# A transformer stack: WKV recurrence, differential attention, NSA with retention, MLP

A Trainium2 kernel in Tile, and a series of changes to it. Each change is traced through the code, then its result is given.

The kernel computes its layers over 256 tokens of width 2048. `dense` streams each weight in pairs of 128-row slabs, splits it into a high and a low float32r part, as the activations already are, and accumulates three matmuls per slab and token half in two `pa` banks. In the first layer, generators for group preparation, products, the recurrence and finishing are interleaved by `merge`, which fixes the order in which the code issues them, while `hook` and `pop` slip small steps between the dense matmuls. Most working tiles are in single-slot or double-slot pools and share tags across phases; all short PSUM results go through `mbank`, four slots of one bank each under tag `m`. The scheduler derives the semaphores from the tile accesses, and a tag's slot passes on once every access of its previous tile is done.

## The inputs

The reference program's inputs, by name, type and shape:

~~~text
x: float32 [1, 256, 2048]
a_mu_proj: float32 [1, 4, 2048]
a_mu_lora: float32 [1, 2, 2048]
a_w_in: float32 [1, 4, 2048, 2048]
a_w0: float32 [1, 2048]
a_w1: float32 [1, 2048, 96]
a_w2: float32 [1, 96, 2048]
a_a0: float32 [1, 2048]
a_a1: float32 [1, 2048, 96]
a_a2: float32 [1, 96, 2048]
a_k_k: float32 [1, 2048]
a_k_a: float32 [1, 2048]
a_r_k: float32 [1, 32, 64]
a_gn_g: float32 [1, 2048]
a_gn_b: float32 [1, 2048]
a_w_out: float32 [1, 2048, 2048]
w_k_shared: float32 [2048, 2048]
w_v_shared: float32 [2048, 2048]
b_w_qg: float32 [1, 2048, 4096]
b_lambda: float32 [1, 4, 128]
b_subln_g: float32 [1, 256]
b_w_out: float32 [1, 2048, 2048]
ln_g: float32 [2, 2048]
ln_b: float32 [2, 2048]
norm_mix_pre_2: float32 [1, 2048]
w_in_2: float32 [1, 2048, 6680]
cmp_pe_k_2: float32 [1, 32, 128]
cmp_w1_k_2: float32 [1, 4096, 128]
cmp_b1_k_2: float32 [1, 128]
cmp_w2_k_2: float32 [1, 128, 128]
cmp_pe_v_2: float32 [1, 32, 128]
cmp_w1_v_2: float32 [1, 4096, 128]
cmp_b1_v_2: float32 [1, 128]
cmp_w2_v_2: float32 [1, 128, 128]
t5_bias_2: float32 [32, 8]
w_out_2: float32 [1, 2048, 2048]
norm_mix_post_2: float32 [1, 2048]
norm_mlp_pre_2: float32 [1, 2048]
w_up_2: float32 [1, 2048, 8192]
w_down_2: float32 [1, 8192, 2048]
norm_mlp_post_2: float32 [1, 2048]
~~~

## The kernel

This version passes the check below. Parts that the changes do not touch are left out, as marked.

~~~python
import math
from contextlib import ExitStack
import numpy as np
import concourse.bass as bass
import concourse.tile as tile
from concourse import mybir
F32 = mybir.dt.float32
FR = mybir.dt.float32r
AF = mybir.ActivationFunctionType
OP = mybir.AluOpType
AX = mybir.AxisListType.X
PS = bass.MemoryType.PSUM
DRAM = bass.MemoryType.DRAM
D = 2048
T = 256
KT = 16
ALPHA = 4.0 ** 0.25
LN_EPS = 1e-5
GN_EPS = 64e-5
RMS_EPS = 1e-6
LAM_INIT = 0.8 - 0.6 * math.exp(-0.3)
MASKED = -1e30
PLAN = 230.0
SP = ((0.35, 0.55), (0.2, 0.8), (0.6, 0.8))
SLOW = 4.0
AHEAD = 2
LAG = 10
def const_tables():
    c = {}
    p = np.arange(128)
    c["ident"] = np.eye(128, dtype=np.float32)
    same = (p[:, None] // 64) == (p[None, :] // 64)
    incl = same & (p[:, None] <= p[None, :])
    excl = same & (p[:, None] < p[None, :])
    c["tri"] = np.concatenate([incl, excl], 1).astype(np.float32)
    s, t = p[:, None] % 64, np.arange(64)[None, :]
    c["mask_a"] = np.concatenate([s <= t, s < t, s <= t], 1).astype(np.float32)
    r = p[:, None] % 64
    c["off"] = (r // 16 > t // 16).astype(np.float32)
    c["bdiag"] = same.astype(np.float32)
    c["id16"] = np.broadcast_to(np.eye(16, dtype=np.float32).reshape(1, 256), (128, 256))
    k = np.arange(256)
    dist = []
    for tt, hi in ((0, 128), (1, 256)):
        q = tt * 128 + p
        d = np.abs(q[:, None] - k[None, :hi]).astype(np.float64)
        dist.append(np.where(k[None, :hi] // 64 <= q[:, None] // 64, d, 1e32))
    c["dist"] = np.concatenate(dist, 1).astype(np.float32)
    inv = 10000.0 ** (-np.arange(0, 256, 2, dtype=np.float64) / 256)
    inv = inv.astype(np.float32).astype(np.float64)
    ang = (np.arange(256, dtype=np.float64)[:, None] * inv[None, :]).astype(np.float32).astype(np.float64)
    c["cos"] = np.cos(ang).reshape(2, 128, 128).transpose(1, 0, 2).reshape(128, 256).astype(np.float32)
    c["sin"] = np.sin(ang).reshape(2, 128, 128).transpose(1, 0, 2).reshape(128, 256).astype(np.float32)
    dec_r = []
    for h in range(4):
        lg = math.log(1.0 - 2.0 ** (-5.0 - h))
        m, q = p[:, None].astype(np.float64), np.arange(256)[None, :]
        full = np.where(q >= m, np.exp(np.maximum(q - m, 0) * lg), 0.0) / 16.0
        dec_r.append(np.concatenate([full, full[:, :128]], 1))
    c["ret"] = np.concatenate(dec_r, 1).astype(np.float32)
    c["v31"] = (p >= 31).astype(np.float32)[:, None]
    off, parts = {}, []
    n = 0
    for name, a in c.items():
        off[name] = (n, a.shape[1])
        parts.append(a)
        n += a.shape[1]
    pack = np.ascontiguousarray(np.concatenate(parts, 1), dtype=np.float32)
    rel = 255 - np.arange(384)
    nn = np.maximum(rel, 0)
    nf = np.maximum(nn, 1).astype(np.float32)
    large = 16 + (np.log(nf / np.float32(16)) / np.float32(np.log(128 / 16)) * np.float32(16)).astype(np.int32)
    large = np.minimum(large, 31)
    bucket = np.where(nn < 16, nn, large)
    onehot = np.zeros((33, 384), np.float32)
    onehot[bucket, np.arange(384)] = 1.0
    onehot[:, rel < 0] = 0.0
    onehot[32, rel < 0] = 1.0
    return pack, off, onehot
_PACK, _OFF, _ONEHOT = const_tables()
def body(tc, I, out, dbg=None, stop=99):
    nc = tc.nc
    V, S, G, PE = nc.vector, nc.scalar, nc.gpsimd, nc.tensor
    dbg = dbg or {}
    with ExitStack() as ctx:
        cst = ctx.enter_context(tc.tile_pool(name="cst", bufs=1))
        wr = ctx.enter_context(tc.tile_pool(name="wr", bufs=4))
        hl = ctx.enter_context(tc.tile_pool(name="hl", bufs=4))
        xp = ctx.enter_context(tc.tile_pool(name="xp", bufs=1))
        res = ctx.enter_context(tc.tile_pool(name="res", bufs=1))
        sm = ctx.enter_context(tc.tile_pool(name="sm", bufs=2))
        pa = ctx.enter_context(tc.tile_pool(name="pa", bufs=4, space=PS))
        pm = ctx.enter_context(tc.tile_pool(name="pm", bufs=4, space=PS))
        dr = ctx.enter_context(tc.tile_pool(name="dr", bufs=2, space=DRAM))
        def mbank(*dims):
            t = pm.tile([128, 512], F32, tag="m", name="m")
            if dims:
                n = int(np.prod(dims))
                names = "abcd"[:len(dims)]
                return t[:, :n].rearrange(
                    f"p ({' '.join(names)}) -> p {' '.join(names)}", **{k: v for k, v in zip(names, dims)})
            return t
        def dump(name, src):
            if name in dbg:
                G.dma_start(dbg[name], src)
        def const(name, pool=cst, eng=None):
            o, n = _OFF[name]
            t = pool.tile([128, n], F32, tag="c_" + name, name="c_" + name)
            (eng or S).dma_start(t, I["consts"][:, o:o + n])
            return t
        def load(pool, name, src, shape, eng=None, **kw):
            t = pool.tile(shape, F32, tag=name, name=name, **kw)
            (eng or S).dma_start(t, src)
            return t
        def bc_rows(src, n):
            return bass.AP(tensor=src.tensor, offset=src.offset, ap=[[0, 128], [1, n]])
        cst.tile([128, 40], F32, name="fill")
        sm.tile([128, 112], F32, tag="fill", name="fill", bufs=1)
        mhalf = cst.tile([128, 1], F32, name="mhalf")
        V.memset(mhalf, -0.5)
        warm = cst.tile([128, 1], F32, name="warm")
        S.copy(warm, mhalf)
        lnc = cst.tile([128, 15, KT], F32, name="lnc")
        def rpow(dst, src, n):
            G.tensor_tensor(dst, src, mhalf.to_broadcast([128, n]), op=OP.pow)
        def transpose(dst, src, n=128):
            PE.transpose(dst, src, ident[:n, :n])
        class HL:
            def __init__(self, n=4):
                self.h = [None] * n
                self.l = [None] * n
            def alloc(self, g, pool=None, tag="x"):
                self.h[g] = (pool or xp).tile([128, 4, T], FR, tag=f"{tag}h{g % 4}", name="xh")
                self.l[g] = (pool or xp).tile([128, 4, T], FR, tag=f"{tag}l{g % 4}", name="xl")
        def split_from(hlx, g, ks, ts, src):
            h, l = hlx.h[g][:, ks, ts], hlx.l[g][:, ks, ts]
            S.copy(h, src)
            V.tensor_sub(l, src, h.bitcast(F32))
        def tok_to_hl(hlx, g, src, tts=(0, 1)):
            if hlx.h[g] is None:
                hlx.alloc(g)
            for tt in tts:
                p = mbank(4, 128)
                for i in range(4):
                    transpose(p[:, i], src[:, tt, 128 * i:128 * i + 128])
                split_from(hlx, g, slice(0, 4), slice(128 * tt, 128 * tt + 128), p)
        soon, side = [], []
        def pop():
            q = soon or side
            if q:
                q.pop(0)()
        def stepped(steps):
            def go():
                if next(steps, "end") is None:
                    side.insert(0, go)
            return go
        def in_turn(gens):
            live, waiting = [], list(gens)
            while live or waiting:
                if waiting:
                    live.append(waiting.pop(0))
                live = [g for g in live if next(g, "end") is None]
                if live or waiting:
                    yield
        def flush():
            while soon or side:
                pop()
        def dense(hlx, w, n=512, ks=None, hook=None):
            acc = [pa.tile([128, 512], F32, tag="acc", name="acc") for _ in range(2)]
            ks = ks or list(range(KT))
            for q in range(0, len(ks), 2):
                raw = wr.tile([128, 2, 512], F32, tag="raw", name="raw")
                r = raw[:, :, :n]
                nc.sync.dma_start(r, w[:, ks[q]:ks[q] + 2, :])
                for i in range(2):
                    wh = hl.tile([128, 512], FR, tag="wh", name="wh")[:, :n]
                    wl = hl.tile([128, 512], FR, tag="wl", name="wl")[:, :n]
                    S.copy(wh, r[:, i])
                    V.tensor_sub(wl, r[:, i], wh.bitcast(F32))
                    k = ks[q + i]
                    g, kk = divmod(k, 4)
                    first, last = q + i == 0, q + i == len(ks) - 1
                    for tt in range(2):
                        sl = slice(128 * tt, 128 * tt + 128)
                        a, b = hlx.h[g][:, kk, sl], hlx.l[g][:, kk, sl]
                        o = acc[tt][:, :n]
                        PE.matmul(o, a, wh, start=first, stop=False)
                        PE.matmul(o, a, wl, start=False, stop=False)
                        PE.matmul(o, b, wh, start=False, stop=last)
                    if hook:
                        hook()
                pop()
            return [a[:, :n] for a in acc]
        def norm_between(hlo, w, evac, finish, hlx, src, gain, offset, w_next, wp):
            def tr(g, tt):
                def go(acc):
# ... lines 197 to 199 left out
                    y = wp.tile([128, 4, 128], F32, tag="y", name="y", bufs=3)
# ... lines 201 to 210 left out
            def first(acc):
                evac(0, 3, acc[0])
                finish(0)
# ... lines 214 to 217 left out
            store = [wp.tile([128, 2, 512], FR, tag=f"lw{i}", name="lw", bufs=1) for i in range(LAG)]
# ... lines 219 to 224 left out
        def residual_ln(res_block, dst):
            stats = sm.tile([128, 2, 4, 6], F32, tag="st", name="st", bufs=1)
            def evac(tt, j, acc):
                d = dst[:, tt, 512 * j:512 * j + 512]
                V.scalar_tensor_tensor(d, res_block(tt, j), ALPHA, acc, op0=OP.mult, op1=OP.add)
                V.bn_stats(stats[:, tt, j], d)
            def finish(tt):
                mv = sm.tile([128, 2], F32, tag="mv", name="mv")
                rs = sm.tile([128, 1], F32, tag="rs", name="rs")
# ... lines 234 to 240 left out
        def gain_rows(dst, gain, offset, after=None):
            for j in range(4):
                for tt in range(2):
                    def piece(j=j, tt=tt):
                        d = dst[:, tt, 512 * j:512 * j + 512]
                        E = (G, V)[j % 2]
# ... lines 247 to 251 left out
        def rows_of(tiles, src):
            n = D // len(tiles)
            for i, t in enumerate(tiles):
                G.dma_start(t, bc_rows(src[n * i:n * i + n], n))
            return [t[:, 512 * i:512 * i + 512] for t in tiles for i in range(n // 512)]
        def pairs(t):
            n = int(np.prod(t.shape[1:]))
            names = "abcd"[:len(t.shape) - 1]
            f = t.rearrange(f"p {' '.join(names)} -> p ({' '.join(names)})") if len(names) > 1 else t
            return [f[:, 1024 * i:1024 * i + 1024].rearrange("p (a n) -> p a n", a=2) for i in range(n // 1024)]
        def lag_block(hlx, w, store, hooks, place=0):
            lag = min(LAG, len(store) + 2)
            acc = [pa.tile([128, 512], F32, tag="acc", name="acc") for _ in range(2)]
            parts = {}
            def products(tt, k):
                g, kk = divmod(k, 4)
                sl = slice(128 * tt, 128 * tt + 128)
                a, b = hlx.h[g][:, kk, sl], hlx.l[g][:, kk, sl]
                wh, wl = parts[k]
                PE.matmul(acc[tt], a, wh, start=k == 0, stop=False)
                PE.matmul(acc[tt], a, wl, start=False, stop=False)
                PE.matmul(acc[tt], b, wh, start=False, stop=k == KT - 1)
            for step in range(KT + lag):
# ... lines 275 to 277 left out
                if step < KT:
                    if step % 2 == 0:
                        raw = wr.tile([128, 2, 512], F32, tag="raw", name="raw")
# ... lines 281 to 285 left out
                    else:
                        wh = hl.tile([128, 512], FR, tag="wh", name="wh")
                        wl = hl.tile([128, 512], FR, tag="wl", name="wl")
# ... lines 289 to 297 left out
        vo = res.tile([128, 2, D], F32, tag="r1", name="vo")
        def stop_here(n):
            return stop <= n
        ho = HL()
        with ExitStack() as actx:
            ap1 = actx.enter_context(tc.tile_pool(name="ap1", bufs=1))
            ap2 = actx.enter_context(tc.tile_pool(name="ap2", bufs=2))
            da = actx.enter_context(tc.tile_pool(name="da", bufs=1, space=DRAM))
            muP = lnc[:, 6:12]
            xg, xxg = [], []
            for g in range(4):
                if g % 2 == 0:
                    x2g = ap1.tile([128, 2, 4, T], F32, tag=f"AT{g // 2}", name="xg")
                xg.append(x2g[:, g % 2])
                if g == 0:
                    nc.sync.dma_start(xg[0][:, 0:2], I["xT"][:, 0:2])
                    nc.sync.dma_start(lnc, I["lnc"])
                    S.dma_start(xg[0][:, 2:4], I["xT"][:, 2:4])
                else:
                    S.dma_start(xg[g], I["xT"][:, 4 * g:4 * g + 4])
            ident = const("ident")
            for g in range(4):
                xx = ap2.tile([128, 4, T], F32, tag=("ZR", "KBt")[g // 2], name="xxg", bufs=(3, 2)[g // 2])
                xxg.append(xx)
                E = G if g else V
                for i in range(0, 4, 2):
                    E.tensor_sub(xx[:, i:i + 2, 1:], xg[g][:, i:i + 2, :T - 1], xg[g][:, i:i + 2, 1:])
                    E.tensor_scalar(xx[:, i:i + 2, 0:1], xg[g][:, i:i + 2, 0:1], -1.0, None, op0=OP.mult)
            turns = [0]
            def mix_place():
                turns[0] += 1
                tag = ("ms", "M", "Y", "sig", "Ei")[turns[0] % 5]
                return ap1.tile([128, 2, T], F32, tag=tag, name="ms")
            def mix(dst, x, xx, which, k):
                V.scalar_tensor_tensor(dst, xx, muP[:, which, k:k + 1], x, op0=OP.mult, op1=OP.add)
            def mix_pair(which, q):
                ms = mix_place()
                g, h = divmod(q, 2)
                for i in range(2):
                    mix(ms[:, i], xg[g][:, 2 * h + i], xxg[g][:, 2 * h + i], which, 2 * q + i)
                return ms
            def mixed(which, ahead=8):
                hx = HL()
                def pair(q):
                    if q % 2 == 0:
                        hx.alloc(q // 2)
                    split_from(hx, q // 2, slice(2 * (q % 2), 2 * (q % 2) + 2), slice(0, T), mix_pair(which, q))
                left = list(range(ahead, 8))
                calls = [0]
                def hook():
                    calls[0] += 1
                    if left and calls[0] % 2:
                        pair(left.pop(0))
                for q in range(ahead):
                    pair(q)
                return hx, hook
            def mixed_again(which):
                hx = HL()
                for q in range(8):
                    xt = ap2.tile([128, 2, T], F32, tag="k0", name="xt")
                    S.dma_start(xt, I["xT"][:, 2 * q:2 * q + 2])
                    xx = ap1.tile([128, 2, T], F32, tag="xx", name="xx")
                    V.tensor_sub(xx[:, :, 1:], xt[:, :, :T - 1], xt[:, :, 1:])
                    V.tensor_scalar(xx[:, :, 0:1], xt[:, :, 0:1], -1.0, None, op0=OP.mult)
                    if q % 2 == 0:
                        hx.alloc(q // 2)
                    ms = ap1.tile([128, 2, T], F32, tag="ms", name="ms")
                    for i in range(2):
                        mix(ms[:, i], xt[:, i], xx[:, i], which, 2 * q + i)
                    split_from(hx, q // 2, slice(2 * (q % 2), 2 * (q % 2) + 2), slice(0, T), ms)
                return hx
            rkd = [da.tile([128, 3, 4, T], F32, name=f"rkd{j}") for j in range(4)]
            hx, ahead = mixed(0, AHEAD)
            def r_block(j, hook=None):
                acc = dense(hx, I["w_r"][j], hook=hook)
                rT = ap1.tile([128, 4, T], F32, tag="E", name="rT")
                def turn(tt, e):
                    p = mbank(4, 128)
                    for i in range(4):
                        transpose(p[:, i], e[:, 128 * i:128 * i + 128])
                    V.tensor_copy(rT[:, :, 128 * tt:128 * tt + 128], p)
                    if tt:
                        G.dma_start(rkd[j][:, 0], rT)
                        dump(f"rT{j}", rT)
                for tt in range(2):
                    e = ap2.tile([128, 512], F32, tag="k0", name="ev")
                    S.copy(e, acc[tt])
                    soon.append(lambda tt=tt, e=e: turn(tt, e))
            hw = ap1.tile([97, T], F32, name="hw")
            ha = ap1.tile([96, T], F32, name="ha")
            V.memset(hw[96:97], 1.0)
            pt = [mbank(256), mbank(256)]
            def low_rank(q, li):
                w1 = ap1.tile([128, 2, 128], F32, tag="pr", name="lw1")
                S.dma_start(w1, I[("w1", "a1")[li]][:, 2 * q:2 * q + 2])
                wp = ap1.tile([128, 2, 2, 128], FR, tag=("f", "tha")[li], name="lwp")
# ... lines 394 to 396 left out
                mh = ap2.tile([128, 2, T], FR, tag="k1", name="mh")
                ml = ap2.tile([128, 2, T], FR, tag="yb", name="ml")
# ... lines 399 to 403 left out
            def low_rank_end():
                S.activation(hw[:96], pt[0][:96], AF.Tanh)
                S.copy(ha, pt[1][:96])
                dump("hw", hw)
                dump("ha", ha)
            r_block(0, ahead)
            for q in range(8):
                for li in range(2):
# ... lines 412 to 416 left out
            a0h = ap1.tile([128, KT], F32, name="a0h")
            kah = ap1.tile([128, KT], F32, name="kah")
            kab = ap1.tile([128, KT], F32, name="kab")
            V.tensor_scalar(a0h, lnc[:, 12], 0.5, None, op0=OP.mult)
            V.tensor_scalar(kah, lnc[:, 13], 0.5, None, op0=OP.mult)
            V.tensor_scalar(kab, kah, -1.0, 1.0, op0=OP.mult, op1=OP.add)
            rkm = ap1.tile([128, KT + 24, 2], F32, name="rkm")[:, :KT]
            V.memset(rkm, 0.0)
            V.tensor_copy(rkm[0:64, :, 0], lnc[0:64, 14])
            V.tensor_copy(rkm[64:128, :, 1], lnc[64:128, 14])
            hx, _ = mixed(1)
            def k_block(j):
                acc = dense(hx, I["w_k"][j])
                kkb = ap1.tile([128, 512], F32, tag="xx", name="kkb")
                S.dma_start(kkb, bc_rows(I["k_k"][512 * j:512 * j + 512], 512))
                kT = ap1.tile([128, 4, T], F32, tag="E", name="kT")
                kkT = ap1.tile([128, 4, T], F32, tag="KB", name="kkT")
                def turn(tt, w, src, dst, cp):
                    p = mbank(4, 128)
                    for i in range(4):
                        transpose(p[:, i], src[:, 128 * i:128 * i + 128])
                    cp(dst[:, :, 128 * tt:128 * tt + 128], p)
                    if tt:
                        G.dma_start(rkd[j][:, w], dst)
                later = []
                for tt in range(2):
                    k0 = ap2.tile([128, 8, 64], F32, tag="k0", name="k0")
                    k1 = ap2.tile([128, 512], F32, tag="k1", name="k1")
                    k0f = k0.rearrange("p a n -> p (a n)")
                    V.tensor_mul(k0f, acc[tt], kkb)
                    S.copy(k1, acc[tt])
                    sq = ap1.tile([128, 8, 64], F32, tag="sq8", name="sq8")
                    S.activation(sq, k0, AF.Square)
                    ss = sm.tile([128, 8], F32, tag="ss", name="ss")
                    V.reduce_sum(ss, sq, axis=AX)
                    V.tensor_scalar(ss, ss, 1e-24, None, op0=OP.max)
                    rpow(ss, ss, 8)
                    G.tensor_mul(k0, k0, ss[:, :, None].to_broadcast([128, 8, 64]))
                    soon.append(lambda tt=tt, k1=k1: turn(tt, 1, k1, kT, S.copy))
                    later.append(lambda tt=tt, k0f=k0f: turn(tt, 2, k0f, kkT, V.tensor_copy))
                soon.extend(later)
            for j in range(4):
                k_block(j)
            hx, _ = mixed(2)
            vs = []
            def v_block(j, hook):
                acc = dense(hx, I["w_v"][j], hook=hook)
                for tt in range(2):
                    S.copy(vo[:, tt, 512 * j:512 * j + 512], acc[tt])
                vs.append(j)
            tables = load(ap1, "tables", I["consts"][:, _OFF["mask_a"][0]:_OFF["id16"][0]], [128, 384])
            off, bdiag = tables[:, 192:256], tables[:, 256:384]
            mask_a = bass.AP(tensor=tables.tensor, offset=tables.offset,
                             ap=[list(tables.ap[0]), [0, 2], [64, 2], [1, 128]])
            id16 = load(ap1, "id16", I["consts"][0:64, _OFF["id16"][0]:_OFF["id16"][0] + 256], [64, 256])
            tri = ap1.tile([128, 256], FR, name="tri")
            trif = ap1.tile([128, 256], F32, tag="pr", name="trif")
            S.dma_start(trif, I["consts"][:, _OFF["tri"][0]:_OFF["mask_a"][0]])
            S.copy(tri, trif)
            d2s = [da.tile([2, 16, 4160], F32, name=f"d2_{i}") for i in range(2)]
            zt = ap1.tile([128, 1040], F32, tag="AT0", name="zt")
            G.memset(zt, 0.0)
            for d2 in d2s:
                G.dma_start(bass.AP(tensor=d2.tensor, offset=d2.offset, ap=[[1040, 128], [1, 1040]]), zt)
            zc, rc = (slice(64, 128), slice(0, 64)), (slice(0, 64), slice(64, 128))
            def wkv_prepare(gi, W):
                c0 = 2 * gi
                u = slice(2 * (gi % 2), 2 * (gi % 2) + 2)
                cols = slice(256 * gi, 256 * gi + 256)
                rkl = load(ap2, "rkl", rkd[gi // 2][:, :, u], [128, 3, 2, T], S)
                rj, kg, kkg = rkl[:, 0], rkl[:, 1], rkl[:, 2]
                w2 = load(ap2, "w2", I["w2"][:, :, cols], [97, 2, 256], S)
                zp = mbank(2, 256)
                for tt in range(2):
                    PE.matmul(zp[:, tt], hw[:, 128 * tt:128 * tt + 128], w2[:, 0], start=True, stop=True)
                sl = ap1.tile([128, 2, 256], FR, tag="tha", name="sl")
                sig = ap1.tile([128, 2, 256], F32, name="sig")
                S.activation(sig, zp, AF.Tanh, scale=0.5)
                V.tensor_scalar(sig, sig, 0.5, 0.5, op0=OP.mult, op1=OP.add)
                sh = ap1.tile([128, 2, 256], FR, tag="f", name="sh")
                S.copy(sh, sig)
                V.tensor_sub(sl, sig, sh.bitcast(F32))
                yield 0.9
                E = ap1.tile([128, 2, 2, 2, 128], F32, tag="E", name="E")
                Ei = ap1.tile([128, 2, 2, 128], F32, tag="Ei", name="Ei")
# ... lines 502 to 509 left out
                PC = sm.tile([128, 2, 4], F32, tag="PC", name="PC", bufs=4)
# ... lines 511 to 513 left out
                tha = ap1.tile([128, 2, 256], F32, tag="tha", name="tha")
                f = ap1.tile([128, 2, 256], F32, tag="f", name="f")
# ... lines 516 to 523 left out
                KB = ap1.tile([128, 2, 2, 4, 64], F32, tag="KB", name="KB")
                ZR = ap2.tile([128, 2, 2, 4, 64], F32, tag="ZR", name="ZR", bufs=3)
# ... lines 526 to 543 left out
                AT = ap1.tile([128, 4, 4, 128], F32, tag=f"AT{gi % 3}", name="AT")
# ... lines 545 to 561 left out
                bon = sm.tile([128, 2, 4], F32, tag="bon", name="bon", bufs=4)
                V.tensor_copy(bon, bp)
                d1 = dr.tile([16, 4160], F32, tag="d1", name="d1")
                ATe = AT.rearrange("p a (t e) n -> p (a t) e n", e=2)
                for eo in range(2):
                    B = slice(64 * (1 - eo), 64 * (1 - eo) + 64)
                    nc.sync.dma_start(bass.AP(tensor=d1.tensor, offset=d1.offset + 4160 * eo,
                                              ap=[[64, 64], [8320, 8], [1, 64]]), ATe[B, :, eo, zc[eo]])
                A16 = ap1.tile([64, 16, 16], F32, tag="A16", name="A16")
                X16 = ap1.tile([64, 2, 16, 16], F32, tag="X16", name="X16")
                pr = ap1.tile([64, 16, 16], F32, tag="pr", name="pr")
# ... lines 573 to 586 left out
            def wkv_products(gi, W, KB, ZR, AT, ATe, PC, bon, d2):
                KBt = ap2.tile([128, 2, 4, 128], F32, tag="KBt", name="KBt")
# ... lines 589 to 594 left out
                Zt = ap1.tile([128, 2, 2, 128], F32, tag="Zt", name="Zt")
                for ct in range(2):
# ... lines 597 to 599 left out
                    for eo in range(2):
                        B = slice(64 * (1 - eo), 64 * (1 - eo) + 64)
                        (S.copy, V.tensor_copy)[eo](Zt[B, ct], p[B, eo::2])
                yield 0.9
                xd = ap1.tile([128, 2, 8, 64], F32, tag="xd", name="xd")
                for eo in range(2):
                    B = slice(64 * (1 - eo), 64 * (1 - eo) + 64)
# ... lines 607 to 615 left out
            def wkv_run(gi, W, AT, ATe, ZR, KBt, PC, bon, xd, Zt):
                cols = slice(256 * gi, 256 * gi + 256)
                X, XT = xd[:, 0], xd[:, 1]
                Bs = [slice(64, 128), slice(0, 64)]
                Ks = [slice(0, 64), slice(64, 128)]
                def mm8(lhs, rhs):
                    p = mbank(8, 64)
                    for m in range(8):
                        for eo in range(2):
                            B = Bs[eo]
                            PE.matmul(p[B, m], lhs(m, eo, B), rhs(m, eo, B), start=True, stop=True)
                    return p
                of = lambda t: (lambda m, eo, B: t[B, m])
                M = ap1.tile([128, 8, 64], F32, tag="M", name="M")
                Y = ap1.tile([128, 8, 64], F32, tag="Y", name="Y")
                XT2 = ap1.tile([128, 8, 64], F32, tag="XT2", name="XT2")
# ... lines 632 to 640 left out
                if gi == 0:
                    dump("XT2", XT2)
                VU = ap1.tile([128, 2, 2, 4, 64], F32, tag="VU", name="VU")
                vg = vo[:, :, cols].rearrange("p t (a n) -> p t a n", a=4)
                S.copy(VU[0:64, :, 0], vg[0:64])
                S.copy(VU[64:128, :, 1], vg[64:128])
                AV = ap1.tile([128, 8, 64], F32, tag="Y", name="AV")
                p = mm8(lambda m, eo, B: AT[Ks[eo], m // 2, 2 * (m % 2) + eo, zc[eo]],
                        lambda m, eo, B: vg[Ks[eo], m % 2, m // 2])
                S.copy(AV, p)
                yield 1.1
                ps = [mbank(2, 2, 64) for _ in range(2)]
                for ct in range(2):
                    for tt in range(2):
                        for eo, h in ((0, 0), (1, 1), (0, 1), (1, 0)):
                            hb = slice(64 * h, 64 * h + 64)
                            PE.matmul(ps[eo][hb, ct, tt], Zt[Bs[eo], ct, tt, hb], XT2[Bs[eo], 4 * ct + 2 * h + tt],
                                      start=True, stop=True)
                for eo in range(2):
                    V.tensor_copy(ZR[:, :, :, 1 + eo], ps[eo])
                yield 0.9
                p = mm8(of(XT2), of(AV))
                for eo in range(2):
                    S.copy(VU[Bs[eo], :, eo], p[Bs[eo]].rearrange("p (a t) n -> p t a n", t=2))
                yield 1.1
                yb = ap2.tile([128, 2, 4, 64], F32, tag="yb", name="yb")
                st = sm.tile([128, 4, 8], F32, tag="gst", name="gst")
                St = None
                for ci in range(4):
                    tt, eo = divmod(ci, 2)
                    B, K = Bs[eo], Ks[eo]
# ... lines 672 to 679 left out
                    if ci < 3:
# ... lines 681 to 684 left out
                        Sn = ap2.tile([128, 2, 128], F32, tag="St", name="St")
# ... lines 686 to 699 left out
            def wkv_finish(gi, yb, st, bon, vg):
                cols = slice(256 * gi, 256 * gi + 256)
                E = V if gi == 7 else G
                y8 = yb.rearrange("p t a n -> p (t a) n")
                sq = ap1.tile([128, 8, 64], F32, tag="sq8", name="sq8")
# ... lines 705 to 712 left out
                gn = ap2.tile([128, 2, 256], F32, tag="k1", name="gn")
# ... lines 714 to 722 left out
            def g_block(j, hook=None, before=None):
                acc = dense(hx, I["w_g"][j], hook=hook)
                before()
                for tt in range(2):
                    th = ap2.tile([128, 512], F32, tag="k0", name="th")
# ... lines 728 to 731 left out
            W = {}
            def begin(gi):
                return wkv_prepare(gi, W)
            def products(gi):
                yield from wkv_products(gi, W, **W.pop(("p", gi)))
            def run(gi):
                while len(vs) <= gi // 2:
                    yield None
                yield from wkv_run(gi, W, **W.pop(gi))
            def finish(gi):
                yield from wkv_finish(gi, **W.pop(("f", gi)))
                W["done"] = gi
            def chain(*gs):
                for g in gs:
                    yield from g
            def slow(g, by):
                for w in g:
                    yield w and w * by
            def merge(*gs):
                live = [[a, i, g, t / (b - a)] for i, (g, t, a, b) in enumerate(gs)]
                while live:
                    m = min(live, key=lambda x: (x[0], x[1]))
                    try:
                        w = next(m[2])
                        m[0] += (w or 0) / m[3]
                        yield w
                    except StopIteration:
                        live.remove(m)
            def program():
                while soon or side:
                    yield None
                yield from slow(begin(0), SLOW)
                yield from slow(merge((products(0), 1.9, 0.0, 1.0), (begin(1), 6.3, 0.0, 0.9)), SLOW)
                for gi in range(8):
                    gs = [(run(gi), 13.7, 0.0, 1.0)]
                    if gi + 1 < 8:
                        gs.append((products(gi + 1), 1.9, *SP[0]))
                    if gi + 2 < 8:
                        gs.append((begin(gi + 2), 6.3, *SP[1]))
                    if gi:
                        gs.append((finish(gi - 1), 0.1, *SP[2]))
                    yield from merge(*gs)
                yield from finish(7)
            steps = program()
            state = dict(spent=0.0, given=0.0)
# ... lines 777 to 783 left out
            def hook():
                state["given"] += PLAN / (8 * KT)
                while state["spent"] < state["given"] and step():
                    pass
# ... lines 788 to 790 left out
            def done_to(gi):
                while W.get("done", -1) < gi:
                    step()
# ... lines 794 to 803 left out
        x1 = res.tile([128, 2, D], F32, tag="r1", name="x1")
        with tc.tile_pool(name="lna", bufs=2) as wp:
            def res_a(tt, j):
                xr = load(wp, "xr", I["x"][128 * tt:128 * tt + 128, 512 * j:512 * j + 512], [128, 512], G, bufs=4)
                return xr
# ... lines 809 to 813 left out
        def silu_gate(o, acc, wp, scale=None, half=0.5):
            th = wp.tile([128, 512], F32, tag="th", name="th")
            S.activation(th, acc, AF.Tanh, scale=half)
            if scale is not None:
                z = wp.tile([128, 512], F32, tag="gz", name="gz")
# ... lines 819 to 822 left out
        def block_T(dst, acc, wp, scale=None):
            def turn(tt, e):
                p = mbank(4, 128)
                for i in range(4):
                    transpose(p[:, i], e[:, 128 * i:128 * i + 128])
                V.tensor_copy(dst[:, :, 128 * tt:128 * tt + 128], p)
            for tt in range(2):
                e = wp.tile([128, 512], F32, tag="ev", name="ev")
# ... lines 831 to 837 left out
        yp_ = ctx.enter_context(tc.tile_pool(name="yp", bufs=1))
        with ExitStack() as bctx:
            b1 = bctx.enter_context(tc.tile_pool(name="b1", bufs=1))
            b2 = bctx.enter_context(tc.tile_pool(name="b2", bufs=2))
            dist = const("dist", b1, G)
            lamp = load(b1, "lamp", bc_rows(I["lam"], 512), [128, 512], G)
            lm = b1.tile([128, 128], F32, name="lm")[:, :4]
# ... lines 845 to 853 left out
            kT = b1.tile([128, 16, T], F32, name="kT")
            vt = b1.tile([128, 2, D], F32, name="vt")
            early = b1.tile([128, 2, D], F32, tag="ob", name="early")
# ... lines 857 to 867 left out
            ob = b1.tile([128, 2, D], F32, tag="ob", name="ob")
            def diff_head(h, qT):
                bias = b2.tile([128, 384], F32, tag="bias", name="bias")
                G.tensor_scalar(bias, dist, -(2.0 ** -(h + 1)), None, op0=OP.mult)
                ss = sm.tile([128, 2], F32, tag="bss", name="bss")
                sbs, aTs, ops = [], [], []
                for tt in range(2):
# ... lines 875 to 879 left out
                    sb = b2.tile([128, 2, 256], F32, tag="sb", name="sb", bufs=4)[:, :, :nk]
# ... lines 881 to 883 left out
                    mx = sm.tile([128, 4], F32, tag="mx", name="mx")
                    sums = sm.tile([128, 2], F32, tag="sums", name="sums")
# ... lines 886 to 896 left out
                for tt in range(2):
# ... lines 898 to 900 left out
                    aT = b2.tile([128, 2, 128], F32, tag="aT", name="aT")
# ... lines 902 to 904 left out
                for tt in range(2):
# ... lines 906 to 908 left out
                    oe = b2.tile([128, 256], F32, tag="oe", name="oe")
                    junk = b2.tile([128, 256], F32, tag="junk", name="junk")
# ... lines 911 to 918 left out
            for j in range(4):
                qT = b2.tile([128, 4, T], F32, tag="qT", name="qT")
# ... lines 921 to 936 left out
        def rms_stats(parts, n=2):
            r = sm.tile([128, n], F32, tag=f"rms{n}", name="rms")
            V.reduce_sum(r, parts, axis=AX)
            V.tensor_scalar(r, r, 1.0 / D, RMS_EPS, op0=OP.mult, op1=OP.add)
            rpow(r, r, n)
            return r
        def square_part(src, tt, j, parts, wp):
            junk = wp.tile([128, 512], F32, tag="ev", name="jk")
            S.activation(junk, src[:, tt, 512 * j:512 * j + 512], AF.Square, accum_out=parts[:, tt, j:j + 1])
        ssC = cst.tile([128, 3, 2, 4], F32, name="ssC")
        with tc.tile_pool(name="lnb", bufs=2) as wp:
            gm = wp.tile([128, 8, KT], F32, tag="gm", name="gm", bufs=1)
# ... lines 949 to 956 left out
        with ExitStack() as cctx:
            c1 = cctx.enter_context(tc.tile_pool(name="c1", bufs=1))
            c2 = cctx.enter_context(tc.tile_pool(name="c2", bufs=2))
            cd = cctx.enter_context(tc.tile_pool(name="cd", bufs=1, space=DRAM))
            wg = c1.tile([128, 4, KT, 32], F32, tag="rt1", name="wg")[:, 0]
            G.dma_start(wg, I["w_gate"])
            few = c1.tile([128, 128], F32, name="few")
# ... lines 964 to 968 left out
            t5s = c1.tile([8, 384], F32, name="t5s")
            t5d = cd.tile([8, 384], F32, name="t5d")
            T5 = c1.tile([128, 8, 256], F32, name="T5")
            t5r = cd.tile([128, 8, 384], F32, name="t5r")
# ... lines 973 to 986 left out
            early = [c1.tile([128, 2, 1024], F32, tag=n_, name="early") for n_ in ("vr", "orr")]
# ... lines 988 to 990 left out
            rs2 = cst.tile([128, 2], F32, name="rs2")
            rs2h = cst.tile([128, 2], F32, name="rs2h")
            places = [yp_.tile([128, 1024], F32, tag=f"x{n_}{i}", name="early") for n_ in "hl" for i in range(2)]
# ... lines 994 to 1000 left out
            qaT = c1.tile([128, 8, T], F32, name="qaT")
            kcat = c1.tile([128, 2, 2, T], F32, name="kcat")
            vcat = c1.tile([128, 2, 2, 256], F32, name="vcat")
            block_T(cT, acc_c, c2, rs2)
            vc = c1.tile([16, 2, 128], F32, name="vc")
            def compress(kv):
                hp = mbank(2, 15)
                def fetch(i):
                    nc.sync.dma_start(cw1[:, i % 2], I["cmp_w1"][kv, :, 4 * i:4 * i + 4])
# ... lines 1010 to 1025 left out
                z = c2.tile([128, 3, 2, 15], F32, tag="cz", name="cz")
# ... lines 1027 to 1045 left out
            gates = c1.tile([128, 2, 64], F32, name="gates")[:, :, :24]
            gT = early[1][:64, 1, 0:256]
            def gate_products():
                whl = c1.tile([128, 2 * KT, 2, 32], FR, tag="rt0", name="whl")[:, :KT]
# ... lines 1050 to 1071 left out
            for i in range(2):
                acc = dense(hx2, I["w_in0"][3 + i])
                for tt in range(2):
                    e = c2.tile([128, 512], F32, tag="ev", name="ev")
                    S.activation(e[:, :256], acc[tt][:, :256], AF.Copy, scale=rs2[:, tt:tt + 1])
                    S.activation(vcat[:, i, tt], acc[tt][:, 256:], AF.Copy, scale=rs2[:, tt:tt + 1])
                    def turn_k(i=i, tt=tt, e=e):
                        p = mbank(2, 128)
                        for g in range(2):
                            transpose(p[:, g], e[:, 128 * g:128 * g + 128])
                        V.tensor_copy(kcat[:, :, i, 128 * tt:128 * tt + 128], p)
                    soon.append(turn_k)
            def nsa_head(h):
                g = h // 4
                scores, turned = [], []
                for tt in range(2):
# ... lines 1088 to 1092 left out
                    sb = c2.tile([128, 2, 256], F32, tag="sb", name="sb")[:, :, :nk]
                    sc = c2.tile([128, 16], F32, tag="sc", name="sc")[:, :nc_]
# ... lines 1095 to 1098 left out
                    mx = sm.tile([128, 3], F32, tag="cmx", name="cmx")
                    sums = sm.tile([128, 3], F32, tag="csums", name="csums")
# ... lines 1101 to 1113 left out
                for tt in range(2):
# ... lines 1115 to 1122 left out
                    aT = c2.tile([128, 4, 128], F32, tag="aT", name="aT")
                    acT = c2.tile([16, 128], F32, tag="acT", name="acT")
# ... lines 1125 to 1142 left out
            for which in range(2):
                rt = c1.tile([128, 8, T], F32, tag=f"rt{which}", name="rt")
                rT_[which] = rt
                for j in range(2):
                    side.append(stepped(nsa_head(2 * which + j)))
                    acc = dense(hx2, I["w_in1"][2 * which + j])
                    for tt in range(2):
                        e = c2.tile([128, 512], F32, tag="ev", name="ev")
                        S.activation(e, acc[tt], AF.Copy, scale=rs2[:, tt:tt + 1])
                        a, b = (c2.tile([128, 4, 128], F32, tag=g_, name="ro") for g_ in ("th", "gz"))
# ... lines 1153 to 1157 left out
                        def turn_r(rt=rt, j=j, tt=tt, a=a):
                            p = mbank(4, 128)
                            for i in range(4):
                                transpose(p[:, i], a[:, i])
                            V.tensor_copy(rt[:, 4 * j:4 * j + 4, 128 * tt:128 * tt + 128], p)
                        soon.append(turn_r)
            vr = c1.tile([128, 2, 1024], F32, tag="vr", name="vr")
            orr = c1.tile([128, 2, 1024], F32, tag="orr", name="orr")
            def ret_head(h):
# ... lines 1167 to 1172 left out
                it = c2.tile([128, 384], F32, tag="sb", name="it")
# ... lines 1174 to 1180 left out
                st = sm.tile([128, 2, 6], F32, tag="rst", name="rst")
                mv = sm.tile([128, 2, 2], F32, tag="rmv", name="rmv")
                rs = sm.tile([128, 2], F32, tag="rrs", name="rrs")
# ... lines 1184 to 1217 left out
        with tc.tile_pool(name="d1", bufs=1) as d1, tc.tile_pool(name="d2", bufs=2) as d2:
            mg = d1.tile([128, 2, D], F32, name="mg")
            gp = load(d1, "gp", bc_rows(I["mix_post"], D), [128, D], G)
            def evac_mix(tt, j, acc):
                V.tensor_mul(mg[:, tt, 512 * j:512 * j + 512], acc, gp[:, 512 * j:512 * j + 512])
                junk = d2.tile([128, 512], F32, tag="jk", name="jk")
                S.activation(junk, acc, AF.Square, accum_out=ssC[:, 1, tt, j:j + 1])
# ... lines 1225 to 1232 left out
            sq3 = cst.tile([128, 2], F32, name="sq3")
# ... lines 1234 to 1238 left out
        with ExitStack() as mctx:
            m1 = mctx.enter_context(tc.tile_pool(name="m1", bufs=1))
            m2 = mctx.enter_context(tc.tile_pool(name="m2", bufs=2))
            dn = m1.tile([128, 2, D], F32, name="dn")
            ssD = cst.tile([128, 2, 4], F32, name="ssD")
            def up(qd):
                hu = HL()
                hus[qd] = hu
                for j in range(4):
                    acc = dense(hx3, I["w_up"][4 * qd + j]) if qd + j else acc_up
                    u = m2.tile([128, 2, 512], F32, tag="u", name="u")
# ... lines 1250 to 1255 left out
            def evac_down(qd, tt, j, acc):
# ... lines 1257 to 1262 left out
                if qd == 3:
                    junk = m2.tile([128, 512], F32, tag="jk", name="jk")
# ... lines 1265 to 1274 left out
            def first_out(acc):
                evac_down(3, 0, 3, acc[0])
                finish_out(0)
            up(0)
            for qd in range(4):
                if qd < 3:
                    up(qd + 1)
                for j in range(4):
# ... lines 1283 to 1285 left out
                    else:
                        store = [p for n_ in "hl" for g in range(4)
                                 for p in pairs(yp_.tile([128, 4, T], FR, tag=f"x{n_}{g}", name="lw"))]
# ... lines 1289 to 1293 left out
def blocks(w):
    k, n = w.shape
    return np.ascontiguousarray(w.reshape(k // 128, 128, n // 512, 512).transpose(2, 1, 0, 3))
def chan(v):
    v = np.asarray(v)
    lead = v.shape[:-1]
    return np.ascontiguousarray(np.moveaxis(v.reshape(lead + (v.shape[-1] // 128, 128)), -1, 0))
# ... lines 1301 to 1333 left out
def kernel(**inputs):
# ... lines 1335 to 1338 left out
    aps = {k: nc.dram_tensor("in_" + k, a.shape, mybir.dt.from_np(a.dtype), kind="ExternalInput").ap()
           for k, a in arrays.items()}
    out = nc.dram_tensor("out_0", (1, T, D), F32, kind="ExternalOutput").ap()
# ... lines 1342 to 1346 left out
~~~

## The check

Each version is built for the chip and then run in the instruction-level simulator with its race detector on. The run must end, and the outputs must be finite and agree with the reference within bounds. A version can fail by a data race (a PSUM bank conflict among them), a semaphore race, a deadlock, NaN or inf, wrong values, a read of memory that it has not written, or a refusal by the build. The simulator fills memory that was never written with NaN and refuses most reads of bytes that still belong to an earlier tile. Tile gives a tile its slot at its first write; tiles of one tag take their slots in the order in which the code first writes them, while other ready work may be reordered; a deadlock over slots is found when the kernel is built.

## Change 1, to the kernel above

~~~diff
--- before.py
+++ after.py
@@ -649,15 +649,15 @@
                         lambda m, eo, B: vg[Ks[eo], m % 2, m // 2])
                 S.copy(AV, p)
                 yield 1.1
-                ps = [mbank(2, 2, 64) for _ in range(2)]
+                p = mbank(2, 2, 2, 64)
                 for ct in range(2):
                     for tt in range(2):
                         for eo, h in ((0, 0), (1, 1), (0, 1), (1, 0)):
                             hb = slice(64 * h, 64 * h + 64)
-                            PE.matmul(ps[eo][hb, ct, tt], Zt[Bs[eo], ct, tt, hb], XT2[Bs[eo], 4 * ct + 2 * h + tt],
+                            PE.matmul(p[hb, ct, tt, eo], Zt[Bs[eo], ct, tt, hb], XT2[Bs[eo], 4 * ct + 2 * h + tt],
                                       start=True, stop=True)
-                for eo in range(2):
-                    V.tensor_copy(ZR[:, :, :, 1 + eo], ps[eo])
+                for ct in range(2):
+                    V.tensor_copy(ZR[:, ct, :, 1:3], p[:, ct])
                 yield 0.9
                 p = mm8(of(XT2), of(AV))
                 for eo in range(2):
~~~

The `Zt` × `XT2` products in `wkv_run` now go to one `mbank` tile instead of one per `eo`, and the copies into `ZR` run per `ct`. Two things are to be checked: whether matmuls from the two row halves `Bs[0]` and `Bs[1]` never write one bank and quadrant of `p` together, and whether `p[:, ct]` matches `ZR[:, ct, :, 1:3]` element for element.

`Bs` is `[slice(64, 128), slice(0, 64)]`, so operands of `eo` 0 sit on PE rows 64–127 and those of `eo` 1 on rows 0–63. The inner loop visits `(0, 0), (1, 1), (0, 1), (1, 0)`. Its second matmul has `eo` 1 and `h` 1: row tile 0, output partitions 64–127. Its third has `eo` 0 and `h` 1: row tile 64, output partitions 64–127 again. `mbank` gives one tile of 512 fp32 columns, a single 2 KiB bank, so the two writes share bank and quadrants and differ only by 64 columns.

Both are neighbours on PE, with no dependency of data. The Trainium skill, "PSUM — Partial Sum Buffer", says that writes from different row tiles of one tiling mode into one bank and quadrant raise the collision error from 4 fp32 columns up and that software must order them; queue order alone does not. Each matmul here writes 64 columns.

The copy is right: `p[:, ct]` runs over `tt`, `eo`, 64, and `ZR[:, ct, :, 1:3]` over the same three, with slot `1 + eo`. The shared bank is what races.

Verdict: it fails with a data race.

Result: the version failed with a data race.

~~~text
PsumBankConflict: PSUM bank conflict (core 0): PE WRITE(m_3188) and the earlier PE WRITE(m_3188) both use PSUM bank 7, partitions 64-95, and nothing orders them: the earlier instruction is PE instruction #1388 and engine PE is only synchronized with PE instructions through #1370. PSUM collision: two Tensor Engine matmuls from different row tiles (stationary operands at SBUF partitions 0 and 64, tiling mode 64x64) write the same PSUM bank quadrant (partitions 64-127 and 64-127) without ordering. The PE array runs different row tiles of one tiling mode concurrently; on trn2 this is NRT error 1004 (PSUM_COLLISION) at 4 or more fp32 columns per matmul and silently wrong sums at 1-2 columns. Order the two with a semaphore wait, or put them on different banks. (neuron-cc's scheduler fences such pairs, in a pass concourse does not run; Tile serializes the accesses to each PSUM bank.)
[cut]
~~~

## Change 2, to the kernel above

~~~diff
--- before.py
+++ after.py
@@ -23,7 +23,7 @@
 PLAN = 230.0
 SP = ((0.35, 0.55), (0.2, 0.8), (0.6, 0.8))
 SLOW = 4.0
-AHEAD = 2
+AHEAD = 1
 LAG = 10
 def const_tables():
     c = {}
~~~

`AHEAD` drops from 2 to 1, so one pair of `mixed(0)` is built before `r_block(0)` and seven are left to its hook. Two things are to be checked: whether each `pair(q)` is issued by the hook before `dense` reads its slices of `hx.h` and `hx.l`, and whether the `mix_place` and `hx` tiles still get their slots in an order that can be met.

`mixed(0, AHEAD)` now calls `pair(0)` and leaves `left` as 1 to 7. `dense` calls the hook once per `k`, after that `k`'s six matmuls, and `if left and calls[0] % 2:` acts on odd calls. So `pair(q)` is issued after `k` = 2q − 2: pair 1 after 0, pair 7 after 12. `dense` first reads the slices of pair `q` at `k` = 2q, which is later for all seven. `hx.alloc(1)` runs inside `pair(2)`, after `k` = 2, and group 1 is first read at `k` = 4; groups 2 and 3 follow after 6 and 10, ahead of 8 and 12.

The pairs keep the order 0 to 7, so `mix_place` hands out `M`, `Y`, `sig`, `Ei`, `ms`, `M`, `Y`, `sig`. Each `ms` tile is read only by its own `split_from`, so pair 5 finds `M` released by pair 0. The `hx` tags are four per part, one tile each. Besides its own `ms` and `hx` tiles, a pair reads only `xg`, `xxg` and `muP`, nothing that `dense` makes, so no wait points back at it.

Verdict: it passes the check.

Result: the version passed the check.

## Change 3, to the kernel above

~~~diff
--- before.py
+++ after.py
@@ -417,18 +417,26 @@
             a0h = ap1.tile([128, KT], F32, name="a0h")
             kah = ap1.tile([128, KT], F32, name="kah")
             kab = ap1.tile([128, KT], F32, name="kab")
-            V.tensor_scalar(a0h, lnc[:, 12], 0.5, None, op0=OP.mult)
-            V.tensor_scalar(kah, lnc[:, 13], 0.5, None, op0=OP.mult)
+            tc.keep_in_program_order(V.tensor_scalar(a0h, lnc[:, 12], 0.5, None, op0=OP.mult))
+            tc.keep_in_program_order(V.tensor_scalar(kah, lnc[:, 13], 0.5, None, op0=OP.mult))
             V.tensor_scalar(kab, kah, -1.0, 1.0, op0=OP.mult, op1=OP.add)
             rkm = ap1.tile([128, KT + 24, 2], F32, name="rkm")[:, :KT]
-            V.memset(rkm, 0.0)
-            V.tensor_copy(rkm[0:64, :, 0], lnc[0:64, 14])
-            V.tensor_copy(rkm[64:128, :, 1], lnc[64:128, 14])
+            tc.keep_in_program_order(V.memset(rkm, 0.0))
+            tc.keep_in_program_order(V.tensor_copy(rkm[0:64, :, 0], lnc[0:64, 14]))
+            tc.keep_in_program_order(V.tensor_copy(rkm[64:128, :, 1], lnc[64:128, 14]))
+            def load_pinned(*a, **kw):
+                t = a[0].tile(a[3], F32, tag=kw.get("tag", a[1]), name=a[1])
+                tc.keep_in_program_order(G.dma_start(t, a[2]))
+                return t
+            tables = load_pinned(ap1, "tables", I["consts"][:, _OFF["mask_a"][0]:_OFF["id16"][0]], [128, 384])
+            id16 = load_pinned(ap1, "id16", I["consts"][0:64, _OFF["id16"][0]:_OFF["id16"][0] + 256], [64, 256])
+            trif = load_pinned(ap1, "trif", I["consts"][:, _OFF["tri"][0]:_OFF["mask_a"][0]], [128, 256], tag="pr")
+            w2s = [load_pinned(ap2, "w2", I["w2"][:, :, 256 * gi:256 * gi + 256], [97, 2, 256]) for gi in range(2)]
             hx, _ = mixed(1)
             def k_block(j):
                 acc = dense(hx, I["w_k"][j])
                 kkb = ap1.tile([128, 512], F32, tag="xx", name="kkb")
-                S.dma_start(kkb, bc_rows(I["k_k"][512 * j:512 * j + 512], 512))
+                tc.keep_in_program_order(G.dma_start(kkb, bc_rows(I["k_k"][512 * j:512 * j + 512], 512)))
                 kT = ap1.tile([128, 4, T], F32, tag="E", name="kT")
                 kkT = ap1.tile([128, 4, T], F32, tag="KB", name="kkT")
                 def turn(tt, w, src, dst, cp):
~~~

Several vector instructions and the `kkb` load are pinned in program order, that load moves to the `G` queue, and pinned early loads of `tables`, `id16`, `trif` and `w2` are added beside the existing ones. Two things are to be checked: whether every pinned instruction's slot is freed by work that can run before it, and whether later tiles of tags `pr`, `tables`, `id16` and `w2` can still get theirs.

`a0h`, `kah` and `rkm` are single tiles under their own names in `ap1`, and their inputs come from `lnc`, loaded at the top. The memset of `rkm` and its two copies are pinned in the order that they need. The pinned `kkb` of `k_block(j)` takes the one `xx` slot from block j − 1, whose readers are that block's two `V.tensor_mul(k0f, acc[tt], kkb)`. Their `k0` slots come back through the last two of four turns in `soon`, and the eight `pop()` calls of each `dense` drain those. The early `trif` takes `pr` from an `lw1` tile of `low_rank` made before it, and the early `tables`, `id16` and `w2` are the first on their slots. Every wait of a pinned instruction thus ends in an earlier line.

The early `tables`, `id16`, `trif` and two `w2` tiles have one access each, the pinned load: later lines rebind the first three names, and `wkv_prepare` loads its own `w2`. A slot is released after all accesses of its tile, here after one DMA. The later `tables`, `id16` and `trif` then take their single slots, and the two slots of `w2` go to `wkv_prepare`. The shapes equal the later ones, so no tag grows.

Verdict: it passes the check.

Result: the version passed the check.

## Change 4, on top of change 3

~~~diff
--- before.py
+++ after.py
@@ -23,7 +23,7 @@
 PLAN = 230.0
 SP = ((0.35, 0.55), (0.2, 0.8), (0.6, 0.8))
 SLOW = 4.0
-AHEAD = 2
+AHEAD = 1
 LAG = 10
 def const_tables():
     c = {}
@@ -145,6 +145,7 @@
                     transpose(p[:, i], src[:, tt, 128 * i:128 * i + 128])
                 split_from(hlx, g, slice(0, 4), slice(128 * tt, 128 * tt + 128), p)
         soon, side = [], []
+        raw0 = []
         def pop():
             q = soon or side
             if q:
@@ -169,9 +170,12 @@
             acc = [pa.tile([128, 512], F32, tag="acc", name="acc") for _ in range(2)]
             ks = ks or list(range(KT))
             for q in range(0, len(ks), 2):
-                raw = wr.tile([128, 2, 512], F32, tag="raw", name="raw")
-                r = raw[:, :, :n]
-                nc.sync.dma_start(r, w[:, ks[q]:ks[q] + 2, :])
+                if raw0:
+                    r = raw0.pop(0)
+                else:
+                    raw = wr.tile([128, 2, 512], F32, tag="raw", name="raw")
+                    r = raw[:, :, :n]
+                    nc.sync.dma_start(r, w[:, ks[q]:ks[q] + 2, :])
                 for i in range(2):
                     wh = hl.tile([128, 512], FR, tag="wh", name="wh")[:, :n]
                     wl = hl.tile([128, 512], FR, tag="wl", name="wl")[:, :n]
@@ -309,13 +313,17 @@
                 if g % 2 == 0:
                     x2g = ap1.tile([128, 2, 4, T], F32, tag=f"AT{g // 2}", name="xg")
                 xg.append(x2g[:, g % 2])
-                if g == 0:
-                    nc.sync.dma_start(xg[0][:, 0:2], I["xT"][:, 0:2])
-                    nc.sync.dma_start(lnc, I["lnc"])
-                    S.dma_start(xg[0][:, 2:4], I["xT"][:, 2:4])
-                else:
-                    S.dma_start(xg[g], I["xT"][:, 4 * g:4 * g + 4])
-            ident = const("ident")
+            tc.keep_in_program_order(nc.sync.dma_start(xg[0][:, 0:2], I["xT"][:, 0:2]))
+            tc.keep_in_program_order(S.dma_start(lnc, I["lnc"]))
+            for i in range(2):
+                raw0.append(wr.tile([128, 2, 512], F32, tag="raw", name="raw"))
+                for k in range(2):
+                    tc.keep_in_program_order(nc.sync.dma_start(raw0[i][:, k], I["w_r"][0][:, 2 * i + k]))
+                if i == 0:
+                    tc.keep_in_program_order(nc.sync.dma_start(xg[0][:, 2:4], I["xT"][:, 2:4]))
+            for g in range(1, 4):
+                tc.keep_in_program_order(nc.sync.dma_start(xg[g], I["xT"][:, 4 * g:4 * g + 4]))
+            ident = const("ident", eng=G)
             for g in range(4):
                 xx = ap2.tile([128, 4, T], F32, tag=("ZR", "KBt")[g // 2], name="xxg", bufs=(3, 2)[g // 2])
                 xxg.append(xx)
@@ -341,15 +349,19 @@
                 def pair(q):
                     if q % 2 == 0:
                         hx.alloc(q // 2)
-                    split_from(hx, q // 2, slice(2 * (q % 2), 2 * (q % 2) + 2), slice(0, T), mix_pair(which, q))
-                left = list(range(ahead, 8))
-                calls = [0]
+                    ks = slice(2 * (q % 2), 2 * (q % 2) + 2)
+                    h, l = hx.h[q // 2][:, ks], hx.l[q // 2][:, ks]
+                    ms = mix_pair(which, q)
+                    S.copy(h, ms)
+                    yield
+                    V.tensor_sub(l, ms, h.bitcast(F32))
+                left = [s for q in range(ahead, 8) for s in [pair(q)] * 2]
                 def hook():
-                    calls[0] += 1
-                    if left and calls[0] % 2:
-                        pair(left.pop(0))
+                    if left:
+                        next(left.pop(0), None)
                 for q in range(ahead):
-                    pair(q)
+                    for _ in pair(q):
+                        pass
                 return hx, hook
             def mixed_again(which):
                 hx = HL()
@@ -367,7 +379,8 @@
                     split_from(hx, q // 2, slice(2 * (q % 2), 2 * (q % 2) + 2), slice(0, T), ms)
                 return hx
             rkd = [da.tile([128, 3, 4, T], F32, name=f"rkd{j}") for j in range(4)]
-            hx, ahead = mixed(0, AHEAD)
+            with tc.manual_schedule(engines={V.engine}):
+                hx, ahead = mixed(0, AHEAD)
             def r_block(j, hook=None):
                 acc = dense(hx, I["w_r"][j], hook=hook)
                 rT = ap1.tile([128, 4, T], F32, tag="E", name="rT")
@@ -472,14 +485,10 @@
                 for tt in range(2):
                     S.copy(vo[:, tt, 512 * j:512 * j + 512], acc[tt])
                 vs.append(j)
-            tables = load(ap1, "tables", I["consts"][:, _OFF["mask_a"][0]:_OFF["id16"][0]], [128, 384])
             off, bdiag = tables[:, 192:256], tables[:, 256:384]
             mask_a = bass.AP(tensor=tables.tensor, offset=tables.offset,
                              ap=[list(tables.ap[0]), [0, 2], [64, 2], [1, 128]])
-            id16 = load(ap1, "id16", I["consts"][0:64, _OFF["id16"][0]:_OFF["id16"][0] + 256], [64, 256])
             tri = ap1.tile([128, 256], FR, name="tri")
-            trif = ap1.tile([128, 256], F32, tag="pr", name="trif")
-            S.dma_start(trif, I["consts"][:, _OFF["tri"][0]:_OFF["mask_a"][0]])
             S.copy(tri, trif)
             d2s = [da.tile([2, 16, 4160], F32, name=f"d2_{i}") for i in range(2)]
             zt = ap1.tile([128, 1040], F32, tag="AT0", name="zt")
@@ -493,7 +502,7 @@
                 cols = slice(256 * gi, 256 * gi + 256)
                 rkl = load(ap2, "rkl", rkd[gi // 2][:, :, u], [128, 3, 2, T], S)
                 rj, kg, kkg = rkl[:, 0], rkl[:, 1], rkl[:, 2]
-                w2 = load(ap2, "w2", I["w2"][:, :, cols], [97, 2, 256], S)
+                w2 = w2s[gi] if gi < 2 else load(ap2, "w2", I["w2"][:, :, cols], [97, 2, 256])
                 zp = mbank(2, 256)
                 for tt in range(2):
                     PE.matmul(zp[:, tt], hw[:, 128 * tt:128 * tt + 128], w2[:, 0], start=True, stop=True)
~~~

The first loads are reordered and pinned, two weight tiles are preloaded through `raw0`, `pair` becomes a two-step generator with `AHEAD` at 1, and the early constant and `w2s` tiles replace later loads. Two things are to be checked: whether both steps of each `pair` are issued before `dense` reads its `hx` slices, and whether `trif`, `tables`, `id16` and `w2s` keep their slots until their last reads.

`left` lists each generator of pairs 1 to 7 twice, 14 entries, and each of the first 14 hook calls advances one. The hook runs after each `k`, so `pair(q)` writes the high part after `k` = 2q − 2 and the low part after `k` = 2q − 1; `dense` reads them at 2q. Pair 7 ends after 13 and is read at 14. `pair(0)` is drained beforehand, as are all eight where `ahead` is 8. The first `dense` is `r_block(0, ahead)`: it pops `raw0` at `q` 0 and 2, which hold slabs 0–1 and 2–3 of `I["w_r"][0]` and use two of four `raw` slots. The pinned loads at the top write slots that no earlier tile held, so none of them waits for a slot.

`tables` and `id16` now have one tile each on a slot of their own. Between the load of `trif` and `S.copy(tri, trif)` the last seven `lw1` tiles of `low_rank` are made on `pr`; they wait for that copy, which depends on none of them and may be reordered ahead of them; the `pr` tile in `wkv_prepare` comes after that copy. The two `w2s` tiles fill both `w2` slots and are read by `begin(0)` and `begin(1)`. The third load belongs to `begin(2)`, which `program` issues after those two generators have ended, so its slot depends on earlier reads only.

Verdict: it passes the check.

Result: the version passed the check.

## Change 5, to the kernel above

~~~diff
--- before.py
+++ after.py
@@ -761,7 +761,7 @@
                 while soon or side:
                     yield None
                 yield from slow(begin(0), SLOW)
-                yield from slow(merge((products(0), 1.9, 0.0, 1.0), (begin(1), 6.3, 0.0, 0.9)), SLOW)
+                yield from slow(merge((begin(1), 6.3, 0.0, 0.7), (products(0), 1.9, 0.8, 1.0)), SLOW)
                 for gi in range(8):
                     gs = [(run(gi), 13.7, 0.0, 1.0)]
                     if gi + 1 < 8:
~~~

In the opening merge of `program`, `begin(1)` is listed first over 0.0–0.7 and `products(0)` is moved to 0.8–1.0. Two things are to be checked: whether `products(0)` issues its reads of the single-slot `KB` before `begin(1)` first writes its own `KB`, and whether the `d2` buffer that `products(0)` reads is left untouched by `begin(1)`.

`KB` comes from `ap1` with `bufs=1`, one slot. `begin(0)` runs to its end and leaves its `KB` there. `products(0)` receives that tile through `W.pop(("p", gi))` and makes `KBt` of it; `wkv_run` takes `KBt` and no `KB`. `merge` always advances the smallest share. `begin(1)` moves by its weight over 6.3 / 0.7 = 9.0, so it would need 7.2 to reach 0.8, and its stated whole is 6.3. All of `begin(1)` is issued before `products(0)` starts.

The first write of `begin(1)` to `KB` therefore waits for the one slot, held by group 0. That slot waits for `products(0)` to transpose the tile towards `KBt`. A transpose is PE work and lands in an `mbank` tile. Tag `m` is first written in code order, so this tile stands behind those in which `begin(1)` multiplies its own `KB` for `AT`; four `m` slots do not alter the order. Those matmuls wait for the write that began the circle.

`d2s` has two buffers, but the build stops at `KB` before their contents matter.

Verdict: it deadlocks.

Result: the version deadlocked.

~~~text
DeadlockException: Deadlock detected!
Tile gn_4911 (needed by I-4912, InstDMACopy from kernel.py::714) is waiting for a slot of tag 'k1' of pool 'ap2' (bufs=2); all of that tag's slots are held by gn_3833, gn_4412.
Tile VU_3603 (needed by I-3604, InstTensorCopy from kernel.py::645) is waiting for a slot of tag 'VU' (without tag= or offset=, a tile's tag is its name) of pool 'ap1' (bufs=1); all of that tag's slots are held by VU_3132.
Tile rkl_3541 (needed by I-3542, InstDMACopy from kernel.py::113) is waiting for a slot of tag 'rkl' (without tag= or offset=, a tile's tag is its name) of pool 'ap2' (bufs=2); all of that tag's slots are held by rkl_2647, rkl_3060.
[cut]
~~~

## Change 6, on top of change 2

~~~diff
--- before.py
+++ after.py
@@ -649,15 +649,15 @@
                         lambda m, eo, B: vg[Ks[eo], m % 2, m // 2])
                 S.copy(AV, p)
                 yield 1.1
-                ps = [mbank(2, 2, 64) for _ in range(2)]
+                p = mbank(2, 2, 2, 64)
                 for ct in range(2):
                     for tt in range(2):
                         for eo, h in ((0, 0), (1, 1), (0, 1), (1, 0)):
                             hb = slice(64 * h, 64 * h + 64)
-                            PE.matmul(ps[eo][hb, ct, tt], Zt[Bs[eo], ct, tt, hb], XT2[Bs[eo], 4 * ct + 2 * h + tt],
+                            PE.matmul(p[hb, ct, tt, eo], Zt[Bs[eo], ct, tt, hb], XT2[Bs[eo], 4 * ct + 2 * h + tt],
                                       start=True, stop=True)
-                for eo in range(2):
-                    V.tensor_copy(ZR[:, :, :, 1 + eo], ps[eo])
+                for ct in range(2):
+                    V.tensor_copy(ZR[:, ct, :, 1:3], p[:, ct])
                 yield 0.9
                 p = mm8(of(XT2), of(AV))
                 for eo in range(2):
@@ -761,7 +761,7 @@
                 while soon or side:
                     yield None
                 yield from slow(begin(0), SLOW)
-                yield from slow(merge((products(0), 1.9, 0.0, 1.0), (begin(1), 6.3, 0.0, 0.9)), SLOW)
+                yield from slow(merge((begin(1), 6.3, 0.0, 0.7), (products(0), 1.9, 0.8, 1.0)), SLOW)
                 for gi in range(8):
                     gs = [(run(gi), 13.7, 0.0, 1.0)]
                     if gi + 1 < 8:
~~~

The `Zt` × `XT2` products in `wkv_run` share one `mbank` tile, copied to `ZR` per `ct`, and the opening merge issues `begin(1)` ahead of `products(0)`. Two things are to be checked: whether matmuls from `Bs[0]` and `Bs[1]` never write one bank and quadrant of `p` together, and whether `products(0)` issues its `KB` reads before `begin(1)` first writes its own `KB`.

`Bs[0]` is rows 64–127 and `Bs[1]` rows 0–63. In the loop, `(1, 1)` writes partitions 64–127 of `p` from row tile 0, and the next turn, `(0, 1)`, writes the same partitions from row tile 64. `p` is one 2 KiB bank, and the Trainium skill, "PSUM — Partial Sum Buffer", counts this as a collision. It is a fault that shows when the matmuls run.

`KB` has one slot in `ap1`. `begin(0)` fills it, and `products(0)` reads it to make `KBt`. In `merge`, `begin(1)` advances by weight over 6.3 / 0.7 = 9.0; share 0.8, where `products(0)` starts, would take 7.2 against a whole of 6.3, so `begin(1)` is issued entirely first.

Its `KB` write waits for the slot of group 0. That waits for the transposes of `products(0)`, which land in an `mbank` tile. Tag `m` is first written in code order, behind the `mbank` tiles for `AT` in `begin(1)`. Those wait for the unwritten `KB`. The build finds this circle, so no matmul on `p` is ever simulated.

Verdict: it deadlocks.

Result: the version deadlocked.

~~~text
DeadlockException: Deadlock detected!
Tile gn_4907 (needed by I-4908, InstDMACopy from kernel.py::714) is waiting for a slot of tag 'k1' of pool 'ap2' (bufs=2); all of that tag's slots are held by gn_3831, gn_4409.
Tile VU_3602 (needed by I-3603, InstTensorCopy from kernel.py::645) is waiting for a slot of tag 'VU' (without tag= or offset=, a tile's tag is its name) of pool 'ap1' (bufs=1); all of that tag's slots are held by VU_3132.
Tile rkl_3540 (needed by I-3541, InstDMACopy from kernel.py::113) is waiting for a slot of tag 'rkl' (without tag= or offset=, a tile's tag is its name) of pool 'ap2' (bufs=2); all of that tag's slots are held by rkl_2647, rkl_3060.
[cut]
~~~
